# A change to a kernel

A Trainium2 kernel in raw Bass. Each change is traced through the code before it is run; then its result is given, and at the end why.

## The inputs

From the reference program:

~~~python
D_MODEL = 1024
BATCH = 1
SEQ = 256
DEPTH = 2
DEC_BATCH = 8
DEC_SEQ = 16
PAST_LEN = 512
CHUNK = 64
N_A = max(1, DEPTH // 2)
N_B = DEPTH - N_A
EPS = 1e-6
D_FF = 2816
PLE_DIM = 256
SSM_EXPAND = 2
D_INNER = SSM_EXPAND * D_MODEL
SSM_HEAD_DIM = 64
SSM_HEADS = D_INNER // SSM_HEAD_DIM
SSM_GROUPS = 4
SSM_HPG = SSM_HEADS // SSM_GROUPS
D_STATE = 128
CONV_W = 4
GN = SSM_GROUPS * D_STATE
CONV_DIM = D_INNER + 2 * GN
IN_A = D_INNER + CONV_DIM + SSM_HEADS
SSD_CHUNK = CHUNK
MLA_HEADS = 16
Q_LORA = 512
KV_LORA = 256
QK_NOPE = 64
QK_ROPE = 32
V_HEAD = 64
ROPE_BASE = 10000.0
ATTN_SCALE = (QK_NOPE + QK_ROPE) ** -0.5
Q_BLOCK = 128
kernel_name = 'yoco_ssd_mla_macaron_stream_step'
~~~

The reference program's inputs, by name, type and shape:

~~~text
x_prompt: float32 [1, 256, 1024]
x_sample: float32 [8, 16, 1024]
p_prompt: float32 [2, 1, 256, 256]
p_sample: float32 [2, 8, 16, 256]
state_conv: float32 [1, 8, 3, 3072]
state_ssm: float32 [1, 8, 32, 64, 128]
cache_kv_latent: float32 [8, 512, 256]
cache_k_rope: float32 [8, 512, 32]
ln_ffn1: float32 [2, 1024]
w1_gate: float32 [2, 1024, 2816]
w1_up: float32 [2, 1024, 2816]
w1_down: float32 [2, 2816, 1024]
ln_mix: float32 [2, 1024]
ln_ffn2: float32 [2, 1024]
w2_gate: float32 [2, 1024, 2816]
w2_up: float32 [2, 1024, 2816]
w2_down: float32 [2, 2816, 1024]
ln_ple: float32 [2, 1024]
w_ple_in: float32 [2, 256, 1024]
w_ple_gate: float32 [2, 1024, 1024]
a_in_proj: float32 [1, 1024, 5152]
a_conv_w: float32 [1, 4, 3072]
a_conv_b: float32 [1, 3072]
a_dt_bias: float32 [1, 32]
a_A_log: float32 [1, 32]
a_D: float32 [1, 32]
a_norm: float32 [1, 2048]
a_out_proj: float32 [1, 2048, 1024]
ln_kv: float32 [1024]
w_kv_a: float32 [1024, 288]
kv_norm: float32 [256]
kr_norm: float32 [32]
w_kv_b: float32 [256, 2048]
k_norm: float32 [64]
b_w_dq: float32 [1, 1024, 512]
b_q_norm: float32 [1, 512]
b_w_q_b: float32 [1, 512, 1536]
b_qn_nope: float32 [1, 64]
b_qn_rope: float32 [1, 32]
b_w_o: float32 [1, 1024, 1024]
~~~

## The kernel

This version passes the check below. Parts that the changes do not touch are left out, as marked.

~~~python
import concourse.bass as bass
from concourse import mybir
from contextlib import ExitStack
import numpy as np
F32 = mybir.dt.float32
F32R = mybir.dt.float32r
ALU = mybir.AluOpType
ACT = mybir.ActivationFunctionType
AX = mybir.AxisListType
P = 128
D_MODEL = 1024
SEQ, STREAMS, STEPS = 256, 8, 16
TOK = SEQ + STREAMS * STEPS
TT = TOK // P
# ... lines 15 to 19 left out
HEADS, HD, GROUPS, N = 32, 64, 4, 128
# ... lines 21 to 24 left out
PAST = 512
KEYS = PAST + STEPS
MH, NOPE, ROPE, VH = 16, 64, 32, 64
QD = NOPE + ROPE
# ... lines 29 to 31 left out
SLOTS = 4
# ... lines 33 to 57 left out
def build(nc, T):
    ctx = ExitStack()
    with ctx:
# ... lines 61 to 71 left out
        ident = sb("ident", [P, P])
        ones = sb("ones", [P, P])
        std = sb("std", [P, TOK])
        rstd = sb("rstd", [P, 2, TOK])
# ... lines 76 to 79 left out
        bank = [pair[i // 2][:, i % 2, :] for i in range(8)]
# ... lines 81 to 88 left out
        with ExitStack() as ssd:
# ... lines 90 to 96 left out
            facc = sb("facc", [P, KD, TOK], F32, ssd)
            zs = sb("zs", [P, 4, TOK], F32, ssd)
            xsT = sb("xsT", [P, 4, TOK], F32, ssd)
            BC = sb("BC", [P, 2, TOK], F32, ssd)
# ... lines 101 to 124 left out
            S = sb("S", [P, STREAMS, 512], F32, ssd)
# ... lines 126 to 137 left out
        with ExitStack() as mla:
# ... lines 139 to 150 left out
            cTh = sb("cTh", [P, 2, 2, KEYS], F32R, mla)
            ckv = sb("ckv", [P, TT, KV_LORA], F32, mla)
            cT = sb("cT", [P, 2, TOK], F32, mla)
# ... lines 154 to 158 left out
            with ExitStack() as split:
                cTb = sb("cTb", [P, 2, 2, KEYS], F32, split)
            cTl = sb("cTl", [P, 2, 2, KEYS], F32R, mla)
# ... lines 162 to 173 left out
        craw = lowA[:, 2560:3584].rearrange("p (k t) -> p k t", k=2)
# ... lines 175 to 185 left out
        rsT = std
        rsT2 = sqt
        ksq = sqacc[:, :, :].rearrange("p a t -> p (a t)")[:, 0:STREAMS * 4 * MH].rearrange(
# ... lines 189 to 203 left out
        blk = sem("blk")
# ... lines 205 to 207 left out
        filled = sem("filled")
# ... lines 209 to 226 left out
        conv_done = sem("conv_done")
# ... lines 228 to 237 left out
        bt_ps = sem("bt_ps")
        y_rstd = sem("y_rstd")
        xw_ready = sem("xw_ready")
        bm_ready = sem("bm_ready")
        g_ps = sem("g_ps")
# ... lines 243 to 262 left out
        f_evac = sem("f_evac")
# ... lines 264 to 283 left out
        past_hi = sem("past_hi")
        past_lo = sem("past_lo")
# ... lines 286 to 288 left out
        past_std = sem("past_std")
        past_rstd = sem("past_rstd")
# ... lines 291 to 296 left out
        rs_turn_ps = sem("rs_turn_ps")
        rs_ev = sem("rs_ev")
        rs_st = sem("rs_st")
# ... lines 300 to 335 left out
        c_ld = [sem(f"c_ld{i}") for i in range(2)]
        rope_ld = sem("rope_ld")
        cn_ld = [sem(f"cn_ld{i}") for i in range(2)]
        sc_ps = sem("sc_ps")
# ... lines 340 to 350 left out
        EX_BANK = (0, 1, 4, 5)
# ... lines 352 to 354 left out
        CRED = SLOTS
        IN_BANK = (6, 7, 1, 2, 6, 7, 6, 7, 6, 7)
        def in_block(g, b):
            return MIX + 1 + MIX_ORDER.index(("in", g, b))
        def out_block(g, b):
            return MIX + 1 + MIX_ORDER.index(("out", g, b))
# ... lines 361 to 371 left out
        def f_pair(g, b):
            return pair[b % 2 if g == GROUPS - 1 or (g == GROUPS - 2 and b >= 2) else 2][:, :, 0:TOK]
# ... lines 374 to 376 left out
        def tiles(t, w=P):
            return slice(t * w, (t + 1) * w)
        def bc(ap, shape, axis):
            return ap.unsqueeze(axis).broadcast_to(shape)
# ... lines 381 to 383 left out
        def rs_past(b0, b1, at, n):
            return bass.AP(rs_rows.tensor, b0 * MH * KEYS + at, [[KEYS, MH * (b1 - b0)], [1, n]])
# ... lines 386 to 440 left out
        def _(pool):
            c = [KD]
            def step(ins):
                c[0] += 1
                ins.then_inc(sq_step, 1)
                pool.wait_ge(sq_step, c[0])
# ... lines 447 to 522 left out
            for e in range(4 * TT):
# ... lines 524 to 531 left out
                pool.tensor_tensor(qr[:, :, H2:ROPE], qr[:, :, H2:ROPE], xs_[:, :, 0:H2], ALU.add).then_inc(q_rows_ready, 1)
# ... lines 533 to 535 left out
            pool.dma_start(kr_rows, krT[NOPE:QD, SEQ:TOK]).then_inc(rope_ld, 16)
            pool.memset(Pb[:, :, KEYS:640], 0.0).then_inc(filled, 1)
            for b in range(STREAMS):
                if b >= 2:
                    pool.wait_ge(past_ps, 8 * (b - 1))
                pool.dma_start(cTb[:, b % 2, :, 0:PAST], T["cacheT"][b]).then_inc(c_ld[b % 2], 16)
                if b == 2:
                    pool.wait_ge(rs_ev, 1)
                    pool.dma_start(bass.AP(rs_rows.tensor, PAST, [[KEYS, MH], [MH * KEYS, STREAMS], [1, STEPS]]),
                                   rsT2[0:MH, P:2 * P]).then_inc(rs_st, 16)
                elif b == 3:
                    pool.wait_ge(stack_hi, 2)
                    for x in (xh, xl):
                        for r in range(2):
                            pool.dma_start(x[ROPE * r:ROPE * r + ROPE, :, SEQ:TOK], x[NOPE:QD, :, SEQ:TOK]).then_inc(rope_ld, 16)
# ... lines 551 to 553 left out
            def past_keys(b):
                if b < 2:
                    pool.wait_ge(past_ps, 8 * (STREAMS - 1 + b))
                    pool.dma_start(cTb[:, b, :, 0:PAST], T["cacheT"][b]).then_inc(c_ld[b], 16)
                else:
                    pool.wait_ge(qc_ps, 8)
                    pool.wait_ge(past_lo, STREAMS + b)
                    pool.dma_start(craw, T["cacheT"][b]).then_inc(c_ld[b % 2], 16)
            def past_rope(b):
# ... lines 563 to 566 left out
                pool.dma_start(kraw[:, 0:PAST], T["krcT"][b]).then_inc(rope_ld, 16)
                pool.dma_start(kraw[:, PAST:KEYS], kr_spread(b)).then_inc(rope_ld, 16)
            past_keys(0)
            past_rope(0)
            pool.wait_ge(rs_ev, 2)
            pool.dma_start(rs_past(0, 6, 0, 3 * P), rsT[0:6 * MH, :]).then_inc(rs_st, 16)
            pool.dma_start(rs_past(0, 6, 3 * P, P), rsT2[0:6 * MH, 0:P]).then_inc(rs_st, 16)
            past_keys(1)
# ... lines 575 to 586 stand in the diff
            pool.dma_start(praw, T["p"][1]).then_inc(p_ld, 16)
            squares(7)
            for k in range(KD):
# ... lines 590 to 593 left out
        def _(act):
            A = nc.scalar.activation
            c = [0]
            def step(ins):
                c[0] += 1
                ins.then_inc(act_chain, 1)
                act.wait_ge(act_chain, c[0])
            def hi_split(n, i=0):
# ... lines 602 to 605 left out
                act.wait_ge(blk, i * SLOTS + (n + 1))
                w = WIDTH[n]
                A(whi[:, r, 0:w], raw[:, r, 0:w], ACT.Copy).then_inc(hi_ready, 1)
# ... lines 609 to 612 left out
            def x_hi(m, k):
                act.wait_ge(h_new, 8 * m + k + 1)
                A(xh[:, k, :], h[:, k, :], ACT.Copy, scale=gains[:, m, k:k + 1]).then_inc(xh_ready, 1)
            def gate_up(u, m=None):
                base = BASE[f"gu{u}"]
                def pair(i, n0, last=False):
                    for j in range(2):
# ... lines 620 to 622 left out
                        A(tg[:, j, :], tg[:, j, :], ACT.Silu).then_inc(sg_ready, 1)
# ... lines 624 to 626 left out
                        A(ah[:, i * 2 + (n0 // 2 + j), :], tu[:, j, :], ACT.Copy).then_inc(ah_ready, 1)
# ... lines 628 to 634 left out
            def down(u, m):
                for j in range(KD):
                    if u % 2 and j == KD - 2:
                        act.wait_ge(p_ld, 16 * (4 + u // 2))
                        A(phi[:, :, :], praw, ACT.Copy).then_inc(ph_ready, 1)
# ... lines 640 to 642 left out
            def kx_hi(k):
                act.wait_ge(h_new, 32 + k + 1)
                A(kxh[:, k, :], h[:, k, :], ACT.Copy, scale=gains[:, NORMS, k:k + 1]).then_inc(kxh_ready, 1)
            def ple_act(l, m):
                for i in range(2):
                    n = BASE[f"pi{l}"] + i
                    hi_split(n + 3)
                    act.wait_ge(blk, CRED + n + 1)
                    if i:
                        norm_std(m)
                    for jj in range(4):
                        A(pin[:, 4 * i + jj, :], bank[PIN_BANK[4 * i + jj]][:, 0:TOK], ACT.Copy).then_inc(pin_ready, 1)
# ... lines 655 to 661 left out
            for r in range(AHEAD):
                act.wait_ge(raw_loaded[r], 16)
                A(whi[:, r, 0:WIDTH[r]], raw[:, r, 0:WIDTH[r]], ACT.Copy).then_inc(hi_ready, 1)
# ... lines 665 to 676 left out
            def silu(g, b):
                s = b % 2
                act.wait_ge(conv_ready, 6 * g + b + 1)
                dst = xsT[:, b, :] if b < 4 else BC[:, b - 4, :]
                A(dst[:, 0:SEQ], cy[:, s, 0:SEQ], ACT.Silu)
                A(dst[:, SEQ:TOK].rearrange("p (s t) -> p s t", t=STEPS), samp(cy[:, s, :])[:, :, 0:STEPS],
                  ACT.Silu).then_inc(conv_done, 1)
            def in_proj(g, b):
# ... lines 685 to 690 stand in the diff
                    act.wait_ge(in_evac, 10 * g + b + 1)
                    A(cy[:, s, 0:CW], xp[:, s, 0:CW], ACT.Identity, bias=cw[:, ch, CONV_W:CONV_W + 1],
                      scale=cw[:, ch, 0:1]).then_inc(c0_ready, 1)
# ... lines 694 to 699 stand in the diff
                hi_split(out_block(g, b) + 3)
            def dt_exps():
                act.preload_act_table(ACT.Exp)
                act.wait_ge(dt_dve, 1)
                A(dts[:, 1, :], dts[:, 1, :], ACT.Exp)
                step(A(dv[1], dv[0], ACT.Abs))
                A(dv[2], dv[1], ACT.Exp, scale=-1.0).then_inc(dt_act, 1)
                act.preload_act_table(ACT.Ln)
# ... lines 708 to 716 stand in the diff
                A(dec[:, 0:STREAMS, :], bank[5][:, 0:STREAMS * HEADS].rearrange("p (s h) -> p s h", h=HEADS), ACT.Exp)
                A(dec[:, STREAMS, :], bank[0][:, 128:160], ACT.Exp).then_inc(da_ready, 1)
            def seg_diff(g, t):
# ... lines 720 to 724 left out
            def seg_exp(g, t):
                A(seg[:, t, :], seg[:, t, :], ACT.Exp, scale=-1.0).then_inc(decay_ready, 1)
            def z_gate(g, i):
                act.wait_ge(in_evac, 10 * g + 7 + i)
                A(zs[:, i, :], zs[:, i, :], ACT.Silu).then_inc(z_done, 1)
            def y_split(g, i):
                act.wait_ge(y_ready, 4 * g + i + 1)
                A(y_hi(g, i), zs[:, i, :], ACT.Copy, scale=ang[:, 4 * g + i:4 * g + i + 1]).then_inc(yh_ready, 1)
# ... lines 733 to 735 left out
            def x_square(k):
                A(facc[:, k, :], h[:, k, :], ACT.Square).then_inc(sq_step, 1)
            for g in range(GROUPS):
# ... lines 739 to 754 left out
                    seg_diff(g, 0)
                in_proj(g, 4)
                if g:
# ... lines 758 to 766 stand in the diff
                elif not last:
                    seg_diff(g, 2)
                    out_proj(g - 1, 3)
# ... lines 770 to 808 left out
            A(rstd[:, 0, :], bank[5][:, 0:TOK], ACT.Copy).then_inc(y_std, 1)
# ... lines 810 to 870 left out
            def q_evac(e):
                cg, t = divmod(e, TT)
                act.wait_ge(q_turn_ps, e + 1)
                src = bank[6 + e % 2][0:QD, :].rearrange("p (h t) -> p h t", h=4)
# ... lines 875 to 924 left out
            def key_weights(k):
                A(wkh[:, k, :], wk[:, k, :], ACT.Copy).then_inc(wk_hi, 1)
            def value_evac(v):
                act.wait_ge(vp_ps, v + 1)
                A(Vp[:, v // 2, 512 * (v % 2):512 * (v % 2) + 512], bank[6 + v % 2][:, :], ACT.Copy).then_inc(vp_ev, 1)
            def past_split(b):
                act.wait_ge(c_ld[b % 2], 16 * (b // 2 + 1))
                A(cTh[:, b % 2, :, 0:PAST], cTb[:, b % 2, :, 0:PAST], ACT.Copy).then_inc(past_hi, 1)
# ... lines 933 to 950 left out
            def p_turned(x):
                act.wait_ge(pt_ps, x + 1)
                A(PT[:, x % 2, :], bank[2 if x % 2 else 6][:, 0:384], ACT.Copy).then_inc(pt_ev, 1)
            act.preload_act_table(ACT.Exp)
# ... lines 955 to 960 stand in the diff
                for i in range(3):
                    past_square(8 * y + i)
                p_turned(2 * y)
                p_turned(2 * y + 1)
                if y == 0:
                    A(rsT2[0:MH, P:2 * P], bank[2][0:MH, 384:512], ACT.Copy).then_inc(rs_ev, 1)
# ... lines 967 to 972 left out
                else:
                    act.wait_ge(rs_turn_ps, 2)
                    A(rsT[0:6 * MH, :], bank[2][0:6 * MH, 0:3 * P], ACT.Copy)
                    A(rsT2[0:6 * MH, 0:P], bank[2][0:6 * MH, 3 * P:4 * P], ACT.Copy).then_inc(rs_ev, 1)
                past_square(8 * y + 5)
                act.wait_ge(po_ps, 2 * y + 2)
# ... lines 979 to 984 stand in the diff
                    act.wait_ge(q_kept, 12)
                    A(z[NOPE:QD, :, SEQ:TOK], Qs[NOPE:QD, 4 * y - 4:4 * y, :, :].rearrange("p b h q -> p (b h q)").rearrange(
                        "p (k c) -> p k c", k=KD), ACT.Copy).then_inc(stack_hi, 1)
                past_square(8 * y + 7)
# ... lines 989 to 1006 stand in the diff
                    ins = A(QCh[:, k, :, 2 * j:2 * j + 2, :],
                            bank[QC_BANK[j % 4]][:, tiles(k, 2 * P)].rearrange("p (h b q) -> p b h q", h=2, b=STREAMS), ACT.Copy)
                ins.then_inc(qc_hi, 1)
                if j == 5:
                    act.preload_act_table(ACT.Exp)
            def s_exp(u):
                s, o = u % 2, 64 + 8 * (u % 2)
                act.wait_ge(s_max_ready, u + 1)
                A(Pb[:, s, 0:KEYS], Pb[:, s, 0:KEYS], ACT.Exp, bias=sm[:, o + 2:o + 3], scale=SCALE,
                  accum_out=sm[:, o + 4:o + 5]).then_inc(s_exp_ready, 1)
            def s_turned(u):
# ... lines 1018 to 1021 left out
                A(PTs[:, b % 2, 0:4, tiles(g)], bank[6].rearrange("p (k q) -> p k q", k=4), ACT.Copy)
                A(PTs[:, b % 2, 4, tiles(g)], bank[0][:, 0:P], ACT.Copy).then_inc(pt_ev, 1)
            def s_latent(n):
                b, k = divmod(n, 2)
                act.wait_ge(po_ps, MH + n + 1)
                A(OL[:, k, b, :, :], bank[1 if k else 7][:, 0:256].rearrange("p (h q) -> p h q", h=MH),
# ... lines 1028 to 1037 stand in the diff
                if u >= 2:
                    s_latent(u - 2)
# ... lines 1040 to 1045 stand in the diff
            for n in range(UNITS - 2, UNITS):
                s_latent(n)
            for i in range(4):
                act.wait_ge(s_head_ps, i + 1)
                A(xh[:, 2 * i:2 * i + 2, SEQ:TOK], bank[HEAD_BANK[i]][:, 0:2 * P].rearrange("p (y q) -> p y q", y=2),
                  ACT.Copy).then_inc(oh_ready, 1)
# ... lines 1052 to 1056 left out
            act.wait_ge(blk, CRED + WO + 8)
# ... lines 1058 to 1063 left out
        def _(dve):
            V = nc.vector
            c = [0]
            def step(ins):
                c[0] += 1
                ins.then_inc(dve_chain, 1)
                dve.wait_ge(dve_chain, c[0])
            def lo_split(n, i=0):
# ... lines 1072 to 1075 left out
                V.tensor_tensor(wlo[:, r, 0:w], raw[:, r, 0:w], whi[:, r, 0:w].bitcast(F32),
                                ALU.subtract).then_inc(lo_ready, 1)
            def norm_rstd(m):
                dve.wait_ge(std_ready, m + (m < 5))
                V.reciprocal(rstd[:, m % 2, :], std[:, :]).then_inc(rstd_ready, 1)
                dve.wait_ge(rstd_ready, m + (m < 5))
            def x_lo(m, k):
                dve.wait_ge(xh_ready, 8 * m + k + 1)
                V.scalar_tensor_tensor(out=xl[:, k, :], in0=h[:, k, :], scalar=gains[:, m, k:k + 1],
                                       in1=xh[:, k, :].bitcast(F32), op0=ALU.mult, op1=ALU.subtract).then_inc(xl_ready, 1)
            def gate_up(u, m, norm_sums=None, behind=None):
                base, r = BASE[f"gu{u}"], rstd[:, m % 2, :]
                def pair(i, n0, last=False):
                    for j in range(2):
                        n, fs = base + n0 + 2 * j, KF * u + n0 // 2 + j
                        dve.wait_ge(blk, i * SLOTS + (CRED + n + 2))
# ... lines 1092 to 1172 left out
            def evac(g, b):
                n, s = in_block(g, b), b % 2
                dve.wait_ge(blk, CRED + n + 1)
                src = bank[IN_BANK[b]]
# ... lines 1177 to 1201 left out
            def dt_step(i):
                if i == 0:
                    V.tensor_tensor(dt_heads, bank[4][0:HEADS, 0:TOK], r[0:HEADS, :], ALU.mult).then_inc(dt_ready, 1)
                if i == 1:
                    dve.wait_ge(dtT_ps, 1)
                    V.tensor_tensor(dv[0], bank[5][:, 0:96].rearrange("p (t h) -> p t h", t=TT),
                                    bc(dts[:, 0, :], (P, TT, HEADS), 1), ALU.add).then_inc(dt_dve, 1)
                if i == 2:
                    dve.wait_ge(dt_act, 1)
                    V.tensor_scalar(dv[3], dv[2], 1.0, None, ALU.add).then_inc(dt_dve, 1)
# ... lines 1212 to 1216 left out
                if i == 3:
# ... lines 1218 to 1221 left out
                    step(V.scalar_tensor_tensor(out=aR[:, :, :], in0=dtR[:, :, :], scalar=-1.0,
                                                in1=bc(dts[:, 1, :], (P, TT, HEADS), 1), op0=ALU.mult, op1=ALU.mult))
                    V.tensor_tensor(am, bc(aR[:, 2, :], (P, STREAMS, HEADS), 1), bc(ind[:, :], (P, STREAMS, HEADS), 2),
                                    ALU.mult).then_inc(dtR_ready, 1)
                if i == 6:
                    dve.wait_ge(dtT_ps, 2)
                    step(V.tensor_copy(acs[:, :, :], bank[0][:, 0:96].rearrange("p (t h) -> p t h", t=TT)))
                    V.tensor_tensor(toend[:, :, :], bank[0][:, 96:192].rearrange("p (t h) -> p t h", t=TT), acs[:, :, :],
                                    ALU.subtract).then_inc(acs_ready, 1)
            def b_rows(g):
# ... lines 1232 to 1237 stand in the diff
            def x_rows(g, t):
                hd, hs = (P, HPG, HD), slice(HPG * g, HPG * g + HPG)
                dve.wait_ge(xt_ps, 3 * g + t + 1)
                v3 = xdt[:, t, :].rearrange("p (h d) -> p h d", h=HPG)
                step(V.tensor_tensor(v3, bank[t][:, :].rearrange("p (h d) -> p h d", h=HPG), bc(dtR[:, t, hs], hd, 2),
                                     ALU.mult))
                V.tensor_tensor(xw[:, t, :].rearrange("p (h d) -> p h d", h=HPG), v3, bc(toend[:, t, hs], hd, 2),
                                ALU.mult).then_inc(xw_ready, 1)
            def g_mask(g):
                dve.wait_ge(g_ps, g + 1)
                V.tensor_tensor(Gm[:, :], bank[5][:, 0:TOK], mask[:, :, :].rearrange("p t l -> p (t l)"),
                                ALU.mult).then_inc(gm_ready, 1)
            def decay_cb(g, t):
# ... lines 1251 to 1253 left out
                V.tensor_tensor(v, v, bc(Gm[:, tiles(t)], (P, HPG, P), 1), ALU.mult).then_inc(decay_cb_ready, 1)
            def y_old(g, k):
# ... lines 1256 to 1259 left out
                V.tensor_tensor(yoff[:, k, :].rearrange("p (h d) -> p h d", h=HPG),
                                bank[3 if k else 4][:, :].rearrange("p (h d) -> p h d", h=HPG),
                                bc(eacs[:, k + 1, HPG * g:HPG * g + HPG], (P, HPG, HD), 2), ALU.mult).then_inc(yo_ready, 1)
# ... lines 1263 to 1267 left out
            def state_second(g):
# ... lines 1269 to 1271 left out
                V.tensor_tensor(S1[:, :], S1[:, :], bank[5][:, :], ALU.add).then_inc(s1_ready, 1)
            def state_add(g, r):
                dve.wait_ge(state_ps, 4 * g + 3 + r // 2)
                for i in (2 * r, 2 * r + 1):
                    b = SORDER[i]
                    dve.wait_ge(s_dec, 8 * g + i + 1)
                    V.tensor_tensor(S[:, b, :], S[:, b, :], state_bank(g, i)[:, :], ALU.add).then_inc(state_ready, 1)
            def y_rows(g):
                dve.wait_ge(y_tile_ps, 3 * g + 3)
                for i in range(5):
                    if i < 4:
                        dve.wait_ge(z_done, 4 * g + i + 1)
                        V.scalar_tensor_tensor(out=xsT[:, i, :], in0=xsT[:, i, :], scalar=dcol[:, 4 * g + i:4 * g + i + 1],
                                               in1=bank[i][:, 0:TOK], op0=ALU.mult, op1=ALU.add).then_inc(y_evac, 1)
                        dve.wait_ge(y_evac, 4 * g + i + 1)
                        V.tensor_tensor(zs[:, i, :], zs[:, i, :], xsT[:, i, :], ALU.mult).then_inc(y_ready, 1)
                    if i:
                        dve.wait_ge(yh_ready, 4 * g + i)
                        V.scalar_tensor_tensor(out=y_lo(g, i - 1), in0=zs[:, i - 1, :],
                                               scalar=ang[:, 4 * g + i - 1:4 * g + i], in1=y_hi(g, i - 1).bitcast(F32),
                                               op0=ALU.mult, op1=ALU.subtract).then_inc(yl_ready, 1)
            def f_add(g, b):
                two = slice(2 * b, 2 * b + 2)
                dve.wait_ge(blk, CRED + out_block(g, b) + 1)
                if g == 0:
                    V.tensor_copy(facc[:, two, :], f_pair(g, b)).then_inc(f_evac, 2)
                else:
                    V.tensor_tensor(facc[:, two, :], facc[:, two, :], f_pair(g, b), ALU.add).then_inc(f_evac, 2)
            def y_square_sum(g):
                for i in range(4):
                    dve.wait_ge(y_sq, 4 * g + i + 1)
                    if g or i > 1:
                        dve.wait_ge(sq_step, y_summed(g) + i - 4)
                        V.tensor_tensor(sqacc[:, 0, :], sqacc[:, 0, :], zs[:, i, :], ALU.add).then_inc(sq_step, 1)
                    elif i == 1:
                        V.tensor_tensor(sqacc[:, 0, :], zs[:, 0, :], zs[:, 1, :], ALU.add).then_inc(sq_step, 1)
# ... lines 1308 to 1319 stand in the diff
            conv(0, 0)
            evac(0, 1)
            dt_step(1)
# ... lines 1323 to 1379 left out
            step(V.reciprocal(rows[:, 0, :], rows[:, 0, :]))
            V.tensor_tensor(std[:, :].rearrange("p (t l) -> p t l", t=TT), bc(ident[:, :], (P, TT, P), 1),
                            bc(rows[:, 0, :], (P, TT, P), 2), ALU.mult).then_inc(y_rstd, 1)
            lo_split(n + 3)
            f_add(GROUPS - 1, 0)
            dve.wait_ge(y_std, 2)
            for b in range(2):
                residual(b)
# ... lines 1388 to 1393 stand in the diff
                x_lo(2, k)
            lo_split(n + 6)
            def norm_square_sum():
                dve.wait_ge(sq_step, y_summed(GROUPS - 1) + 2)
                step(V.tensor_tensor(sqacc[:, 0, :], facc[:, 0, :], facc[:, 1, :], ALU.add))
                for k in range(2, KD):
# ... lines 1400 to 1402 left out
                    ins = V.tensor_tensor(sqacc[:, 0, :], sqacc[:, 0, :], facc[:, k, :], ALU.add)
# ... lines 1404 to 1418 left out
            def token_rows(x):
                dve.wait_ge(row_std, x + 1)
                V.reciprocal(rows[:, x, :], rows[:, x, :]).then_inc(rows_ready, 1)
                dve.wait_ge(rows_ready, x + 1)
            token_rows(0)
            dve.wait_ge(blk, CRED + KV + 3)
# ... lines 1425 to 1468 left out
            for cg in range(4):
# ... lines 1470 to 1472 left out
                for t in range(TT):
# ... lines 1474 to 1485 left out
                    src = bank[3 * (cg % 2) + t][:, 0:384].rearrange("p (h d) -> p h d", h=4)
# ... lines 1487 to 1497 left out
            for w in range(ITEMS):
# ... lines 1499 to 1502 left out
                if w >= 4:
                    V.reciprocal(rsn[:, 8 * (w - 4):8 * (w - 4) + 8], sm[:, o + 8:o + 16]).then_inc(key_rows_ready, 1)
# ... lines 1505 to 1510 left out
                src = bank[EX_BANK[w % 4]][:, :].rearrange("p (h d) -> p h d", h=8)
                kv_ = kn[:, w % 2, :].rearrange("p (h d) -> p h d", h=8)
                V.tensor_copy(kv_[:, :, NOPE:QD], bc(krow[:, w // 2, NOPE:QD], (P, 8, ROPE), 1))
                V.tensor_tensor(kv_[:, :, 0:NOPE], src, bc(sm[:, o + 16:o + 24], (P, 8, NOPE), 2), ALU.mult).then_inc(key_rows_ready, 1)
            def key_weights(k):
                dve.wait_ge(wk_hi, k + 1)
                V.tensor_tensor(wkl[:, k, :], wk[:, k, :], wkh[:, k, :].bitcast(F32), ALU.subtract).then_inc(wk_lo, 1)
            def past_split(b):
                dve.wait_ge(past_hi, b + 1)
                V.tensor_tensor(cTl[:, b % 2, :, 0:PAST], cTb[:, b % 2, :, 0:PAST], cTh[:, b % 2, :, 0:PAST].bitcast(F32),
                                ALU.subtract).then_inc(past_lo, 1)
# ... lines 1522 to 1526 left out
            def p_max(x):
# ... lines 1528 to 1531 left out
                V.tensor_tensor(Pb[:, s, 0:384], bank[4 + s][:, 0:384], mk, ALU.add).then_inc(p_masked, 1)
# ... lines 1533 to 1540 left out
            def p_norm(x):
                s, o = x % 2, 48 + 8 * (x % 2)
                dve.wait_ge(p_exp_ready, x + 1)
                step(V.reciprocal(sm[:, o + 6:o + 8], sm[:, o + 4:o + 6]))
                V.tensor_scalar(Pb[:, s, 0:128], Pb[:, s, 0:128], sm[:, o + 6:o + 7], None, ALU.mult)
                V.tensor_scalar(Pb[:, s, 128:384], Pb[:, s, 128:384], sm[:, o + 7:o + 8], None, ALU.mult).then_inc(p_ready, 1)
            p_max(0)
            p_max(1)
# ... lines 1549 to 1554 stand in the diff
                for i in range(8):
                    past_sums(8 * y + i)
                    if i == 2 and more:
# ... lines 1558 to 1560 left out
                    if i == 5:
                        if more:
                            p_norm(2 * y + 2)
                        dve.wait_ge(oh_ready, y + 1)
                        V.tensor_tensor(xl[:, y, 0:SEQ], bank[7 if y % 2 else 3][:, 0:SEQ], xh[:, y, 0:SEQ].bitcast(F32),
# ... lines 1566 to 1571 stand in the diff
                        z, b0 = ((xh, 0), (xl, 4))[y - 3]
                        dve.wait_ge(rope_ld, 80)
                        V.tensor_tensor(z[NOPE:QD, :, SEQ:TOK],
                                        Qs[NOPE:QD, b0:b0 + 4, :, :].rearrange("p b h q -> p (b h q)").rearrange(
                                            "p (k c) -> p k c", k=KD), z[NOPE:QD, :, SEQ:TOK].bitcast(F32),
                                        ALU.subtract).then_inc(stack_lo, 1)
# ... lines 1578 to 1595 stand in the diff
                    ins = V.tensor_tensor(QCl[:, k, :, 2 * j:2 * j + 2, :],
                                          bank[QC_BANK[j % 4]][:, tiles(k, 2 * P)].rearrange("p (h b q) -> p b h q", h=2, b=STREAMS),
                                          QCh[:, k, :, 2 * j:2 * j + 2, :].bitcast(F32), ALU.subtract)
# ... lines 1599 to 1601 left out
            def s_max(u):
                s, o = u % 2, 64 + 8 * (u % 2)
                p, r = (t[:, s, 0:KEYS].rearrange("p (a t) -> p a t", a=2) for t in (Pb, kn))
                dve.wait_ge(pt_ps, MH + max(u - 1, 0))
                dve.wait_ge(rk_ld[s], 16 * (u // 2 + 1))
                dve.wait_ge(sc_ps, u + 1)
                step(V.tensor_tensor(p, pair[1][:, :, 0:KEYS // 2], r, ALU.mult))
                V.tensor_tensor(p, p, pair[2][:, :, 0:KEYS // 2], ALU.add).then_inc(s_added, 1)
                dve.wait_ge(s_added, u + 1)
                step(V.reduce_max(sm[:, o:o + 1], Pb[:, s, 0:KEYS], axis=AX.X))
                V.tensor_scalar(sm[:, o + 2:o + 3], sm[:, o:o + 1], -SCALE, None, ALU.mult).then_inc(s_max_ready, 1)
# ... lines 1613 to 1620 stand in the diff
                step(V.reciprocal(sm[:, o + 5:o + 6], sm[:, o + 4:o + 5]))
# ... lines 1622 to 1629 stand in the diff
                lo_split(WO + b)
            for i in range(4):
                two = slice(2 * i, 2 * i + 2)
                dve.wait_ge(oh_ready, MH // 2 + i + 1)
                V.tensor_tensor(xl[:, two, SEQ:TOK], bank[HEAD_BANK[i]][:, 0:2 * P].rearrange("p (y q) -> p y q", y=2),
                                xh[:, two, SEQ:TOK].bitcast(F32), ALU.subtract).then_inc(ol_ready, 1)
            for b in range(6):
                lo_split(WO + b + 3)
                dve.wait_ge(blk, CRED + WO + b + 1)
                V.tensor_tensor(h[:, b, :], h[:, b, :], bank[2 + b % 4][:, 0:TOK], ALU.add).then_inc(h_new, 1)
# ... lines 1640 to 1642 left out
            for b in (6, 7):
                dve.wait_ge(blk, CRED + WO + b + 1)
                V.tensor_tensor(h[:, b, :], h[:, b, :], bank[2 + b % 4][:, 0:TOK], ALU.add).then_inc(h_new, 1)
# ... lines 1646 to 1652 left out
        def _(pe):
            M = nc.tensor.matmul
# ... lines 1655 to 1667 left out
            def norm_sum(m):
                pe.wait_ge(sq_done, m + 1)
                M(bank[NORM_BANK[m]][:, 0:TOK], ones[:, :], sqacc[:, m % 2, :], start=True, stop=True).then_inc(ms_ready, 1)
# ... lines 1671 to 1743 left out
            ins.then_inc(blk, 1)
            norm_sum(1)
            def in_proj(g, b):
# ... lines 1747 to 1754 left out
                product(bank[IN_BANK[b]][:, 0:TOK], n % SLOTS, 0, KD, *X, True, True).then_inc(blk, 1)
            def out_proj(g, b):
                n = out_block(g, b)
                weights(n)
                for x in range(2):
# ... lines 1760 to 1764 left out
                    else:
                        pe.wait_ge(f_evac, 8 * g + j - (3 if g == GROUPS - 1 else 1))
# ... lines 1767 to 1771 left out
                ins.then_inc(blk, 1)
# ... lines 1773 to 1778 left out
            def decay_sums():
                pe.wait_ge(dtR_ready, 1)
                for t in range(TT):
                    M(bank[0][:, 32 * t:32 * t + 32], mask[:, t, :], aR[:, t, :], start=True, stop=True)
                    M(bank[0][:, 96 + 32 * t:128 + 32 * t], ones[:, :] if t < 2 else same[:, :], aR[:, t, :],
                      start=True, stop=True)
                for t in range(TT):
                    M(bank[4][0:HEADS, tiles(t)], aR[:, t, :], mask[:, t, :], start=True, stop=True)
# ... lines 1787 to 1810 stand in the diff
                pe.wait_ge(s_ld, 16 * (g + 1))
                pe.wait_ge(bm_ready, g + 1)
                for e in range(2):
                    for j in range(4):
                        b = 2 * j + e
                        ins = M(bank[3][32 * j:32 * j + 32, :], Cm[:, b, :], S[:, b, :], start=e == 0, stop=e == 1)
# ... lines 1817 to 1819 left out
                M(bank[5][:, :], Brow[:, 1, :], xw[:, 1, :], start=True, stop=True).then_inc(state_ps, 1)
            def old_state(g):
                pe.wait_ge(s1_ready, 2 * g + 1)
                M(bank[4][:, :], BC[:, 1, tiles(1)], S1[:, :], start=True, stop=True).then_inc(y_old_ps, 1)
# ... lines 1824 to 2091 left out
            def s_scores(u):
                b, g = divmod(u, 2)
                s = b % 2
                if g == 0:
                    pe.wait_ge(past_lo, STREAMS + b + 1)
# ... lines 2097 to 2109 left out
                ins.then_inc(sc_ps, 1)
# ... lines 2111 to 2125 left out
            pe.wait_ge(rs_ev, 2)
# ... lines 2127 to 2130 left out
            absorb(7)
            for u in range(UNITS):
                if u == 0:
# ... lines 2134 to 2140 stand in the diff
                    pe.wait_ge(rs_ev, 3)
                if u >= 2:
                    s_values(u - 2)
                pe.wait_ge(p_ready, MH + u + 1)
                pe.wait_ge(pt_ev, MH + u)
                for j in range(5):
                    ins = nc.tensor.transpose(bank[6][:, tiles(j)] if j < 4 else bank[0][:, 0:P], Pb[:, u % 2, tiles(j)], ident[:, :])
# ... lines 2148 to 2158 left out
            for b in range(6):
# ... lines 2160 to 2166 left out
                ins.then_inc(blk, 1)
# ... lines 2168 to 2170 left out
            for k in range(KD):
                for b in (6, 7):
                    ins = product(bank[2 + b % 4][:, 0:TOK], (WO + b) % SLOTS, k, k + 1, *X, k == 0, k == KD - 1)
                    if b == 6 and k == KD - 1:
                        ins.then_inc(blk, 1)
                if k < KD - 1:
                    ins.then_inc(wo_ps, 1)
            ins.then_inc(blk, 1)
# ... lines 2179 to 2187 left out
    A = {k: np.asarray(v) for k, v in inp.items()}
# ... lines 2189 to 2296 left out
~~~

## The check

Each version is built for the chip and then run in the instruction-level simulator with its race detector on. The run must end, and the outputs must be finite and agree with the reference within bounds. A version can fail by a data race, a semaphore race, a deadlock, NaN or inf, wrong values, a read of memory that it has not written, or a refusal by the build. The simulator fills memory that was never written with NaN and refuses most reads of bytes that still belong to an earlier tile.

## Change 1, to the kernel above

~~~diff
--- before.py
+++ after.py
@@ -575,12 +575,13 @@
             pool.wait_ge(p_masked, MH)
             pool.memset(vnew, 0.0).then_inc(filled, 1)
             past_rope(1)
-            pool.wait_ge(rs_ev, 3)
-            pool.dma_start(rs_past(6, 8, 0, 3 * P), rsT[0:2 * MH, :]).then_inc(rs_st, 16)
-            pool.dma_start(rs_past(6, 8, 3 * P, P), rsT2[0:2 * MH, 0:P]).then_inc(rs_st, 16)
             for b in range(2, STREAMS):
                 past_keys(b)
                 past_rope(b)
+                if b == 2:
+                    pool.wait_ge(rs_ev, 3)
+                    pool.dma_start(rs_past(6, 8, 0, 3 * P), rsT[0:2 * MH, :]).then_inc(rs_st, 16)
+                    pool.dma_start(rs_past(6, 8, 3 * P, P), rsT2[0:2 * MH, 0:P]).then_inc(rs_st, 16)
             pool.wait_ge(cn_ld[1], 32 * 4)
             pool.wait_ge(cn_ld[1], 16 * 4)
             squares(6)
@@ -685,6 +686,9 @@
                 s = b % 2
                 if g or b:
                     hi_split(in_block(g, b) + 3)
+                if b == 5 and g == 0:
+                    act.preload_act_table(ACT.Exp)
+                    decay_rows()
                 if b < 6:
                     ch = channels(g, b)
                     step(A(samp(xp[:, s, :])[:, :, 0:3], cstate[:, ch, :].rearrange("p (s t) -> p s t", t=3), ACT.Copy))
@@ -694,6 +698,9 @@
                     A(cout[:, ch, 0:3], xp[:, s, SEQ:SEQ + 3], ACT.Copy)
                     A(cout[:, ch, 3:27].rearrange("p (s t) -> p s t", t=3), samp(xp[:, s, :])[:, :, STEPS:STEPS + 3],
                       ACT.Copy).then_inc(cout_ready, 1)
+                if b == 5 and g == 0:
+                    decay_exps()
+                    act.preload_act_table(ACT.Silu)
                 if 1 <= b <= 6 and (g or 1 < b < 6):
                     silu(g, b - 1)
             def out_proj(g, b):
@@ -708,9 +715,10 @@
             def dt_log():
                 act.wait_ge(dt_dve, 2)
                 A(dv[6], dv[3], ACT.Ln).then_inc(dt_act, 1)
-            def decay_exps():
+            def decay_rows():
                 act.wait_ge(dtT_ps, 2)
                 A(acsT[:, :], bank[4][0:HEADS, 0:TOK], ACT.Copy)
+            def decay_exps():
                 act.wait_ge(acs_ready, 1)
                 A(toend[:], toend[:], ACT.Exp)
                 A(eacs[:], acs[:], ACT.Exp)
@@ -758,9 +766,6 @@
                     seg_diff(g, 1)
                 if g and not last:
                     out_proj(g - 1, 2)
-                if g == 0:
-                    decay_exps()
-                    act.preload_act_table(ACT.Silu)
                 in_proj(g, 5)
                 if g == 0:
                     silu(0, 5)
@@ -955,6 +960,13 @@
             value_evac(2)
             p_exp(0)
             p_exp(1)
+            def keys_split(b):
+                s = b % 2
+                act.wait_ge(c_ld[s], 16 * (STREAMS // 2 + b // 2 + 1))
+                if b >= 2:
+                    act.wait_ge(sc_ps, 2 * b - 2)
+                A(cTh[:, s, :, 0:PAST], craw if b >= 2 else cTb[:, s, :, 0:PAST], ACT.Copy)
+                A(cTh[:, s, :, PAST:KEYS], cT[:, :, SEQ + STEPS * b:SEQ + STEPS * b + STEPS], ACT.Copy).then_inc(past_hi, 1)
             value_evac(3)
             past_split(1)
             for y in range(MH // 2):
@@ -979,6 +991,8 @@
                 A(xh[:, y, 0:SEQ], bank[7 if y % 2 else 3][:, 0:SEQ], ACT.Copy).then_inc(oh_ready, 1)
                 if 2 <= y + 1 < STREAMS:
                     past_split(y + 1)
+                elif y + 1 == STREAMS:
+                    keys_split(0)
                 past_square(8 * y + 6)
                 if y in (1, 2):
                     z = (xh, xl)[y - 1]
@@ -989,18 +1003,14 @@
                 if y == MH // 2 - 2:
                     act.wait_ge(past_sum, 48)
                     A(ksq[:, :, 0:6], ksq[:, :, 0:6], ACT.Sqrt, bias=EPS, scale=1.0 / NOPE).then_inc(past_std, 1)
-            def keys_split(b):
-                s = b % 2
-                act.wait_ge(c_ld[s], 16 * (STREAMS // 2 + b // 2 + 1))
+            def rope_split(b):
                 if b >= 2:
                     act.wait_ge(sc_ps, 2 * b - 2)
-                A(cTh[:, s, :, 0:PAST], craw if b >= 2 else cTb[:, s, :, 0:PAST], ACT.Copy)
-                A(cTh[:, s, :, PAST:KEYS], cT[:, :, SEQ + STEPS * b:SEQ + STEPS * b + STEPS], ACT.Copy).then_inc(past_hi, 1)
                 act.wait_ge(rope_ld, 80 + 32 * (b + 1))
                 A(k_stack(b), kraw, ACT.Copy).then_inc(stack_hi, 1)
             act.wait_ge(past_sum, 8 * STREAMS)
             A(ksq[:, :, 6:8], ksq[:, :, 6:8], ACT.Sqrt, bias=EPS, scale=1.0 / NOPE).then_inc(past_std, 1)
-            keys_split(0)
+            rope_split(0)
             for j in range(8):
                 act.wait_ge(qc_ps, j + 1)
                 for k in range(2):
@@ -1028,10 +1038,7 @@
                   ACT.Copy).then_inc(s_out_kept, 1)
             s_exp(0)
             keys_split(1)
-            act.wait_ge(rs_turn_ps, 3)
-            act.wait_ge(rs_st, 16 * 3)
-            A(rsT[0:2 * MH, :], bank[1][0:2 * MH, 0:3 * P], ACT.Copy)
-            A(rsT2[0:2 * MH, 0:P], bank[1][0:2 * MH, 3 * P:4 * P], ACT.Copy).then_inc(rs_ev, 1)
+            rope_split(1)
             for u in range(UNITS):
                 if u % 2 and u // 2 + 2 < STREAMS:
                     keys_split(u // 2 + 2)
@@ -1040,6 +1047,13 @@
                 if u + 1 < UNITS:
                     s_exp(u + 1)
                 s_turned(u)
+                if u % 2 and u // 2 + 2 < STREAMS:
+                    rope_split(u // 2 + 2)
+                if u == 1:
+                    act.wait_ge(rs_turn_ps, 3)
+                    act.wait_ge(rs_st, 16 * 3)
+                    A(rsT[0:2 * MH, :], bank[1][0:2 * MH, 0:3 * P], ACT.Copy)
+                    A(rsT2[0:2 * MH, 0:P], bank[1][0:2 * MH, 3 * P:4 * P], ACT.Copy).then_inc(rs_ev, 1)
             act.wait_ge(sc_ps, UNITS)
             for b in range(AHEAD):
                 hi_split(WO + b)
@@ -1232,6 +1246,7 @@
                 dve.wait_ge(bt_ps, g + 1)
                 step(V.tensor_copy(Brow[:, :, :], bank[3][:, 0:TOK].rearrange("p (t n) -> p t n", t=TT)))
                 V.tensor_tensor(Bm[:, :, :], bc(Brow[:, 2, :], (P, 2, P), 1), bc(par[:, :], (P, 2, P), 2), ALU.mult)
+                dve.wait_ge(conv_done, 6 * g + 6)
                 dve.wait_ge(filled, 3)
                 V.tensor_copy(bass.AP(Cm, 0, [[STREAMS * 32, P], [64, STREAMS // 2], [32 + STEPS, 2], [1, STEPS]]),
                               BC[:, 1, SEQ:TOK].rearrange("p (j e t) -> p j e t", e=2, t=STEPS)).then_inc(bm_ready, 1)
@@ -1308,12 +1323,22 @@
             def out_proj(g, b):
                 lo_split(out_block(g, b) + 3)
                 f_add(g, b)
+            def residual_part(b):
+                two = slice(2 * b, 2 * b + 2)
+                dve.wait_ge(f_evac, 8 * (GROUPS - 1))
+                step(V.tensor_tensor(facc[:, two, :], facc[:, two, :], bc(rstd[:, 0, :], (P, 2, TOK), 1), ALU.mult))
+                step(V.tensor_tensor(h[:, two, :], h[:, two, :], facc[:, two, :], ALU.add))
             def residual(b):
                 two = slice(2 * b, 2 * b + 2)
-                if b:
+                if 0 < b < 3:
                     f_add(GROUPS - 1, b)
-                dve.wait_ge(f_evac, 8 * (GROUPS - 1) + 2 * b + 2)
-                step(V.tensor_tensor(facc[:, two, :], facc[:, two, :], bc(rstd[:, 0, :], (P, 2, TOK), 1), ALU.mult))
+                if b < 3:
+                    dve.wait_ge(f_evac, 8 * (GROUPS - 1) + 2 * b + 2)
+                    src = facc[:, two, :]
+                else:
+                    dve.wait_ge(blk, CRED + out_block(GROUPS - 1, b) + 1)
+                    src = f_pair(GROUPS - 1, b)
+                step(V.tensor_tensor(facc[:, two, :], src, bc(rstd[:, 0, :], (P, 2, TOK), 1), ALU.mult))
                 V.tensor_tensor(h[:, two, :], h[:, two, :], facc[:, two, :], ALU.add).then_inc(h_new, 2)
             dt_step(0)
             evac(0, 0)
@@ -1388,6 +1413,8 @@
                 lo_split(n + 4 + b)
                 x_lo(2, 2 * b)
                 x_lo(2, 2 * b + 1)
+                if b == 0:
+                    residual_part(3)
             residual(2)
             residual(3)
             for k in range(4, KD):
@@ -1549,6 +1576,14 @@
             key_weights(1)
             p_norm(0)
             p_norm(1)
+            def keys_split(b):
+                s = b % 2
+                new = slice(SEQ + STEPS * b, SEQ + STEPS * b + STEPS)
+                dve.wait_ge(past_hi, STREAMS + b + 1)
+                V.tensor_tensor(cTl[:, s, :, 0:PAST], craw if b >= 2 else cTb[:, s, :, 0:PAST], cTh[:, s, :, 0:PAST].bitcast(F32),
+                                ALU.subtract)
+                V.tensor_tensor(cTl[:, s, :, PAST:KEYS], cT[:, :, new], cTh[:, s, :, PAST:KEYS].bitcast(F32),
+                                ALU.subtract).then_inc(past_lo, 1)
             past_split(1)
             for y in range(MH // 2):
                 more = y + 1 < MH // 2
@@ -1566,6 +1601,8 @@
                                         ALU.subtract).then_inc(ol_ready, 1)
                         if 2 <= y + 1 < STREAMS:
                             past_split(y + 1)
+                        elif y + 1 == STREAMS:
+                            keys_split(0)
                     if i == 6 and more:
                         p_norm(2 * y + 3)
                     if y in (3, 4) and i == 0:
@@ -1578,18 +1615,11 @@
                     if not more and i < 3:
                         dve.wait_ge(past_std, 1)
                         V.reciprocal(ksq[:, :, 2 * i:2 * i + 2], ksq[:, :, 2 * i:2 * i + 2]).then_inc(past_rstd, 1)
-            def keys_split(b):
-                s = b % 2
-                new = slice(SEQ + STEPS * b, SEQ + STEPS * b + STEPS)
-                dve.wait_ge(past_hi, STREAMS + b + 1)
-                V.tensor_tensor(cTl[:, s, :, 0:PAST], craw if b >= 2 else cTb[:, s, :, 0:PAST], cTh[:, s, :, 0:PAST].bitcast(F32),
-                                ALU.subtract)
-                V.tensor_tensor(cTl[:, s, :, PAST:KEYS], cT[:, :, new], cTh[:, s, :, PAST:KEYS].bitcast(F32),
-                                ALU.subtract).then_inc(past_lo, 1)
+            def rope_split(b):
                 lo = slice(ROPE, 2 * ROPE)
                 dve.wait_ge(stack_hi, 2 + b + 1)
                 V.tensor_tensor(k_stack(b)[lo, :], kraw[lo, :], k_stack(b)[lo, :].bitcast(F32), ALU.subtract).then_inc(stack_lo, 1)
-            keys_split(0)
+            rope_split(0)
             def absorbed(j):
                 dve.wait_ge(qc_hi, j + 1)
                 for k in range(2):
@@ -1613,8 +1643,6 @@
             s_max(0)
             absorbed(6)
             absorbed(7)
-            dve.wait_ge(past_std, 2)
-            V.reciprocal(ksq[:, :, 6:8], ksq[:, :, 6:8]).then_inc(past_rstd, 1)
             for u in range(UNITS):
                 s, o = u % 2, 64 + 8 * (u % 2)
                 dve.wait_ge(s_exp_ready, u + 1)
@@ -1622,8 +1650,14 @@
                 V.tensor_scalar(Pb[:, s, 0:KEYS], Pb[:, s, 0:KEYS], sm[:, o + 5:o + 6], None, ALU.mult).then_inc(p_ready, 1)
                 if u == 0:
                     keys_split(1)
+                    rope_split(1)
+                elif u % 2 == 0 and u // 2 + 1 < STREAMS:
+                    rope_split(u // 2 + 1)
                 if u + 1 < UNITS:
                     s_max(u + 1)
+                if u == 0:
+                    dve.wait_ge(past_std, 2)
+                    V.reciprocal(ksq[:, :, 6:8], ksq[:, :, 6:8]).then_inc(past_rstd, 1)
                 if u % 2 and u // 2 + 2 < STREAMS:
                     keys_split(u // 2 + 2)
             for b in range(AHEAD):
@@ -1787,24 +1821,26 @@
                 M(bank[5][:, 0:STREAMS * HEADS], ones[:, :], am.rearrange("p s h -> p (s h)"), start=True,
                   stop=True).then_inc(dtT_ps, 1)
             def turns(g):
-                pe.wait_ge(conv_done, 6 * g + 6)
+                pe.wait_ge(conv_done, 6 * g + 4)
                 if g:
                     pe.wait_ge(state_ready, 8 * g)
-                for t in range(TT):
-                    ins = nc.tensor.transpose(bank[3][:, tiles(t)], BC[:, 0, tiles(t)], ident[:, :])
-                ins.then_inc(bt_ps, 1)
-                if g:
-                    pe.wait_ge(f_evac, 8 * g - (4 if g == GROUPS - 1 else 0))
                 else:
                     pe.wait_ge(acs_ready, 1)
                     pe.wait_ge(da_ready, 1)
                 for t in range(TT):
-                    ins = M(bank[5][:, tiles(t)], BC[:, 0, tiles(t)], BC[:, 1, tiles(t)], start=True, stop=True)
-                ins.then_inc(g_ps, 1)
-                for t in range(TT):
                     for i in range(4):
                         ins = nc.tensor.transpose(bank[t][:, tiles(i)], xsT[:, i, tiles(t)], ident[:, :])
                     ins.then_inc(xt_ps, 1)
+                pe.wait_ge(conv_done, 6 * g + 5)
+                for t in range(TT):
+                    ins = nc.tensor.transpose(bank[3][:, tiles(t)], BC[:, 0, tiles(t)], ident[:, :])
+                ins.then_inc(bt_ps, 1)
+                pe.wait_ge(conv_done, 6 * g + 6)
+                if g:
+                    pe.wait_ge(f_evac, 8 * g - (4 if g == GROUPS - 1 else 0))
+                for t in range(TT):
+                    ins = M(bank[5][:, tiles(t)], BC[:, 0, tiles(t)], BC[:, 1, tiles(t)], start=True, stop=True)
+                ins.then_inc(g_ps, 1)
             def first_states(g):
                 pe.wait_ge(xw_ready, 3 * g + 1)
                 M(bank[4][:, :], Brow[:, 0, :], xw[:, 0, :], start=True, stop=True).then_inc(state_ps, 1)
@@ -2134,7 +2170,7 @@
                     pe.wait_ge(qc_ev, 8)
                 if u + 1 < UNITS:
                     s_scores(u + 1)
-                if u == 0:
+                if u == 1:
                     pe.wait_ge(past_rstd, 4)
                     rs_turn(bank[1], 6, 8)
                 if u == 3:
~~~

### Trace

1. Hunks in order.
 - Pool: the `rs_ev` 3 wait and two `rs_past(6, 8, ...)` stores move behind `past_keys(2)`, `past_rope(2)`.
 - ACT `in_proj`: at g=0, b=5 it takes in `decay_rows` (bank 4 to `acsT`) and `decay_exps` (banks 5, 0; `da_ready`). The old call before `in_proj(g, 5)` goes.
 - ACT: `keys_split` (`cTh`, `past_hi`) is split from `rope_split` (`k_stack`, `stack_hi`). `keys_split(0)` moves into y=7, and the third `rs_ev` evacuation to the end of u=1.
 - DVE `b_rows`: adds a `conv_done` wait.
 - DVE residuals: `residual_part(3)` is new, and `residual(3)` reads PSUM directly without `f_add`.
 - DVE: the same keys/rope split (`cTl`, `past_lo`, `stack_lo`). The `ksq[:, :, 6:8]` reciprocal moves behind `s_max(1)`.
 - PE `turns`: x transposes (banks 0-2) come first, then B (bank 3), then G (bank 5).
 - PE: `rs_turn(bank[1], 6, 8)` moves from u=0 to u=1.

2. Pool. Does the later `rs_ev` wait close a cycle? `past_keys(2)` waits `qc_ps` 8 and `past_lo` 10. `past_split` gives 8, `keys_split(0)` 9, and `keys_split(1)` on DVE at u=0 gives 10. The third `rs_ev` comes from ACT at the end of u=1, after `keys_split(2)` (`c_ld[0]` at 16*(4+1+1)=96) and `rope_split(2)` (`rope_ld` at 80+96=176). Both loads are issued before Pool's `rs_ev` 3 wait, so ACT is fed. `past_keys(3)` comes after it and is first needed by ACT at u=3. The wait lines of `past_rope` are left out; their order against the keys is unchanged.

3. The `rs_ev` chain: ACT at u=1 waits `rs_turn_ps` 3. PE issues that turn at u=1 after `past_rstd` 4, which DVE gives at u=0 after `s_max(1)`; `past_std` 2 is set by ACT before `rope_split(0)`. Before the turn PE runs `s_scores(2)`, needing `past_lo` 10, given by DVE at u=0. No cycle appears. `rsT` is overwritten only after `rs_st` 48: the new rows (16) plus two stores (32), all issued before `past_keys(1)`.

4. Is bank 1 free and held long enough? `s_latent` reads bank 7 for even n and bank 1 for odd n. PE calls `s_values(u - 2)`, so bank 1 is first written for n=1 at u=3. There `if u == 3:` with `pe.wait_ge(rs_ev, 3)` stands before `s_values(1)`. Scores use pairs 1 and 2 (banks 2-5), and P turns use banks 6 and 0. The absorbed-query banks are released by `qc_ev` 8 at u=0. Bank 1 is safe.

5. The `rs_past(6, 8)` rows now reach DRAM later. They serve streams 6 and 7, that is units 12 to 15, while the store follows ACT u=1. The `rk_ld` loads are left out. The printed split at 6 streams fits a late wait, and `s_max(0)` already ran before the old reciprocal, so unit 0 never needed these rows.

6. `keys_split(0)` at y=7 on ACT waits `c_ld[0]` at 16*(4+0+1)=80. Loads 0, 2, 4, 6 give 64, and `past_keys(0)` gives 80 after `past_ps` 56, when streams 0-6 are finished. PE's reads of slot 0 (stream 6) are over before `cTh` slot 0 is written. Can ACT block itself? Stream 7's squares are still being taken on ACT at that point, but 56 asks only for streams up to 6, and `past_keys(0)` precedes Pool's `rs_ev` 2. This closes.

7. `cTl` is allocated after `split` closes, so it may lie over `cTb`. Does DVE destroy bytes that ACT still reads? DVE waits `past_hi` STREAMS+0+1=9, which ACT gives on the last of its two copies. The subtraction is element for element in place, as in `past_split`. The new columns PAST:KEYS come from `cT`, not `cTb`. `past_keys(1)` touches slot 1 after `past_ps` 64.

8. Rope trips. DVE: `rope_split(0)` before the loop, `rope_split(1)` at u=0, then u=2 gives 2, up to u=12 giving 7; u=14 gives 8 and is excluded. ACT: 0 and 1 before the loop, then u=1 gives 2, up to u=11 giving 7. DVE at u=2 waits `stack_hi` 5, after ACT's `s_turned(1)`. That needs PE's transposes at u=1, which need `p_ready` MH+2, and DVE gives that at the start of u=1. ACT's `s_exp(2)` needs `s_max(2)`, which DVE runs in u=1. No circle. `s_scores(4)` runs on PE at u=3, after DVE's rope 2 becomes possible. For b=7, both splits wait `sc_ps` 12, so stream 5's scores are finished and slot 1 is free.

9. Key trips: ACT u=1 to 11 odd give keys 2 to 7, and DVE the same after `s_max(u+1)`. `craw` is reloaded only after `past_lo` STREAMS+b, DVE's last read. It closes.

10. SSM on ACT. In `in_proj(0, 5)`, `hi_split`, the `in_evac` wait and the c0 work now run before `acs_ready`. Formerly ACT waited `acs_ready` before all of these, so DVE's step 6 cannot depend on them. Copy and Identity run between the Exp preload and the exps; the Trainium skill's ScalarE page says cheap functions such as copy and identity appear in every set. `acsT` and the exps still precede `da_ready` on this FIFO engine.

11. `turns(0)`: banks 0-2 are now written first, but after `acs_ready` 1 and `da_ready` 1, which follow all reads of banks 0 and 5 by the decay code. Banks 1 and 2 also held in-blocks 2 and 3; `conv_done` 4 implies their evacuation. ACT issues the silus in order b=0 to 3. `BC[:, 0]` is transposed after +5, and G uses `BC[:, 1]` after +6. ACT gives `da_ready` before `silu(0, 4)`, so no wait is circular.

12. `turns(g)`, g>0: the x transposes lose the preceding `f_evac` wait. Do output partials sit in banks 0-2? `f_pair` puts g=0, 1 and g=2, b<2 in pair 2 (banks 4, 5). Only g=2, b>=2 uses pairs 0 and 1, and the old wait for g=3 was 8*3-4=20, which never covered those, so it was not what protected banks 0-2. Bank 0's previous y tile was read in `y_rows(g-1)` before `yl_ready`, which the out products consuming that y must await; `state_ready` 8g is kept. The order of these blocks on PE is in left-out lines.

13. `b_rows` copies `BC[:, 1]`. Formerly `bt_ps` implied `conv_done` 6g+6; now it implies +5 only. The added `dve.wait_ge(conv_done, 6 * g + 6)` restores it before the Cm copy.

14. Residual 3: `residual_part(3)` after `f_evac` 24 adds rstd times the first three groups into `h[:, 6:8]`; `residual(3)` adds rstd times group 3 straight from `f_pair(3, 3)`, so the sum is the same. Only one tensor operand is PSUM, and `step` separates dependent operations. `h_new` still grows by 2 per residual.

15. `f_evac` now ends at 30 instead of 32. PE's visible waits: g=3, j=7 asks 24+7-3=28, given by `f_add(3, 1)`; j=5 asks 26, given by `f_add(3, 0)`. A later wait for 32 would hang, but none is printed; PE's lines after the out projections are left out. Release of pair 1 by data passes through `h_new` and `xl_ready`, both later than the PSUM read.

16. Nothing printed fails. The riskiest new access is the x transposes into banks 0-2, closed by `da_ready` at g=0 and by `state_ready` and `conv_done` later. The residual risk lies in unseen waits on `f_evac` or `rs_st`. The forecast is a pass.

Verdict before the run: it passes the check (chance of passing: 80 in 100).

### Result

The version passed the check.

## Why change 1 passed

A near version failed with a data race:

~~~text
RaceCondition: Single-core race (core 0)
READ(BC) without proper synchronization with prior op WRITE(BC) which is Activation instruction #307, but this READ is only synchronized with Activation instructions through #305.
Prior Instruction I-1288 : ACT Activation out=[dt.float32@BC_set+640:[[768, 128], [1, 128]]] in=[dt.float32@cy_set+671:[[824, 128], [19, 8], [1, 16]], 0, 1, 0] func=ActivationFunctionType.Silu  update:S[conv_done]++1
Current Instruction I-3688 : DVE TensorCopy wait:S[filled]>=3 out=[dt.float32@Cm_set:[[256, 128], [64, 4], [48, 2], [1, 16]]] in=[dt.float32@BC_set+640:[[768, 128], [1, 128]]]  update:S[bm_ready]++1
~~~

From that version to this one:

~~~diff
--- before.py
+++ after.py
@@ -1247,4 +1247,5 @@
                 step(V.tensor_copy(Brow[:, :, :], bank[3][:, 0:TOK].rearrange("p (t n) -> p t n", t=TT)))
                 V.tensor_tensor(Bm[:, :, :], bc(Brow[:, 2, :], (P, 2, P), 1), bc(par[:, :], (P, 2, P), 2), ALU.mult)
+                dve.wait_ge(conv_done, 6 * g + 6)
                 dve.wait_ge(filled, 3)
                 V.tensor_copy(bass.AP(Cm, 0, [[STREAMS * 32, P], [64, STREAMS // 2], [32 + STEPS, 2], [1, STEPS]]),
~~~

The place most easily broken is `b_rows`, which copies `BC[:, 1, SEQ:TOK]` into `Cm`. For g > 0 its only earlier link to that silu was `dve.wait_ge(bt_ps, g + 1)`. In the kernel before the change PE ran `pe.wait_ge(conv_done, 6 * g + 6)` before the B transposes, so `bt_ps` carried all six silus to DVE. Now `turns` transposes B after `6 * g + 5`, and the `+ 6` wait stands after `bt_ps`, in front of the G products. `bt_ps` thus vouches for `BC[:, 0]` only.

The added `dve.wait_ge(conv_done, 6 * g + 6)` orders the copy after the sixth silu. The near version differs by that one line. Its message names the pair: the Silu, Activation instruction #307, that writes `BC_set+640` and increments `conv_done`, and the DVE TensorCopy into `Cm_set` that waits only on `filled`. DVE was synchronized through #305. Each `silu` issues two activations and only the second increments `conv_done`, so #306 and #307 are the two of block 5, and DVE's order ended before both.

The deciding rule is the message's: a read must be ordered after the prior write. The overview page also says that engines synchronize only through semaphores.

On a chip. No chip run of this version is shown, and a pass in the simulator leaves that open.

The trace in hindsight. The forecast was right. Step 13 decided it: it saw that `bt_ps` now implies only `+5` and closed the read with the added wait, which the near run confirms. Step 16 nevertheless ranked the x transposes as the riskiest access.

One step is false as worded. Step 12: "Only g=2, b>=2 uses pairs 0 and 1". `f_pair` also sends every block of g=3 there; those partials belong to the group whose `turns` is being traced.

Steps 5, 12 and 15 leaned on left-out lines: the `rk_ld` loads, the order of blocks on PE, and later `f_evac` waits. The pass settles, in the simulator, that no `f_evac` wait for 32 hangs and that the later `rs_past(6, 8)` stores are in time.

To carry over. When a producer's wait is split so that its signal is raised earlier, list every consumer that relied on that signal for data the signal no longer covers, and check that each still has a wait that covers that data, directly or through other engines' waits.
